# S5 layer: the copies that re-lay the activated output from group order to channel order move from the SP queue to the ACT queue

A Trainium2 kernel in raw Bass, reviewed for correctness before it was run.

## The reference

~~~python
import math
import jax, jax.numpy as jnp
from jax import lax
import numpy as np
D_MODEL = 1024
BATCH = 1
SEQ = 1024
DEPTH = 2
DEC_BATCH = 8
DEC_SEQ = 1
PAST_LEN = 8192
PAGE_SIZE = 128
N_MIXERS = 2
N_DN_LAYERS = (DEPTH + 1) // 2
N_S5_LAYERS = DEPTH // 2
DN_QK_HEADS = 8
DN_V_HEADS = 16
DN_HEAD_K = 128
DN_HEAD_V = 128
DN_KEY_DIM = DN_QK_HEADS * DN_HEAD_K
DN_VAL_DIM = DN_V_HEADS * DN_HEAD_V
DN_CONV_DIM = 2 * DN_KEY_DIM + DN_VAL_DIM
DN_CONV_W = 4
DN_CHUNK = 64
DN_IN_DIM = DN_CONV_DIM + DN_VAL_DIM + 2 * DN_V_HEADS
S5_GROUP = 16
S5_GROUPS = D_MODEL // S5_GROUP
S5_STATE = 64
FFN_HIDDEN = -(-(8 * D_MODEL) // (3 * 256)) * 256
EPS = 1e-6
kernel_name = 'hybrid_gdn_s5_decoder_step'
def rmsnorm(x, g):
    xf = x.astype(jnp.float32)
    y = xf * lax.rsqrt(jnp.mean(xf * xf, axis=-1, keepdims=True) + EPS) * g.astype(jnp.float32)
    return y.astype(x.dtype)
def l2norm(x):
    return x * lax.rsqrt(jnp.sum(x * x, axis=-1, keepdims=True) + EPS)
def short_conv(x, buf, w):
    L = x.shape[1]
    xp = jnp.concatenate([buf, x], axis=1)
    y = xp[:, 0:L] * w[0]
    for j in range(1, DN_CONV_W):
        y = y + xp[:, j:j + L] * w[j]
    return jax.nn.silu(y), xp[:, L:]
def gated_delta_chunked(q, k, v, beta, g, s0):
    bsz, L, H, dk = q.shape
    dv = v.shape[-1]
    C = DN_CHUNK
    n = L // C
    def to_chunks(t):
        t = t.reshape((bsz, n, C) + t.shape[2:])
        return jnp.moveaxis(t, (1, 2), (0, 3))
    qc, kc, vc, bc, gc = map(to_chunks, (q, k, v, beta, g))
    gc = jnp.cumsum(gc, axis=-1)
    incl = jnp.tril(jnp.ones((C, C), dtype=bool))
    strict = jnp.tril(jnp.ones((C, C), dtype=bool), k=-1)
    diff = gc[..., :, None] - gc[..., None, :]
    decay = jnp.exp(jnp.where(incl, diff, -jnp.inf))
    kb = kc * bc[..., None]
    lmat = jnp.where(strict, jnp.einsum('nbhid,nbhjd->nbhij', kb, kc) * decay, 0.0)
    eye = jnp.eye(C, dtype=q.dtype)
    rhs = jnp.concatenate([kb * jnp.exp(gc)[..., None], vc * bc[..., None]], axis=-1)
    sol = lax.linalg.triangular_solve(eye + lmat, rhs, left_side=True, lower=True, unit_diagonal=True)
    wc, uc = sol[..., :dk], sol[..., dk:]
    qk = jnp.einsum('nbhid,nbhjd->nbhij', qc, kc) * decay
    def step(S, xs):
        q_i, k_i, w_i, u_i, qk_i, g_i = xs
        v_new = u_i - jnp.einsum('bhck,bhkv->bhcv', w_i, S)
        o = (jnp.einsum('bhck,bhkv->bhcv', q_i * jnp.exp(g_i)[..., None], S)
             + jnp.einsum('bhij,bhjv->bhiv', qk_i, v_new))
        g_last = g_i[..., -1]
        k_dec = k_i * jnp.exp(g_last[..., None] - g_i)[..., None]
        S = S * jnp.exp(g_last)[..., None, None] + jnp.einsum('bhck,bhcv->bhkv', k_dec, v_new)
        return S, o
    s_final, oc = lax.scan(step, s0, (qc, kc, wc, uc, qk, gc))
    o = jnp.moveaxis(oc, (0, 3), (1, 2)).reshape(bsz, L, H, dv)
    return o, s_final
def gated_delta_recurrent(q, k, v, beta, g, s0):
    def step(S, xs):
        q_t, k_t, v_t, b_t, g_t = xs
        S = S * jnp.exp(g_t)[..., None, None]
        kv = jnp.einsum('bhkv,bhk->bhv', S, k_t)
        S = S + jnp.einsum('bhk,bhv->bhkv', k_t, (v_t - kv) * b_t[..., None])
        return S, jnp.einsum('bhkv,bhk->bhv', S, q_t)
    xs = tuple(jnp.moveaxis(t, 1, 0) for t in (q, k, v, beta, g))
    s_final, o = lax.scan(step, s0, xs)
    return jnp.moveaxis(o, 0, 1), s_final
def gated_deltanet(h, s0, conv0, w_in, conv_w, a_log, dt_bias, norm_g, w_out, chunked):
    bsz, L, _ = h.shape
    f32 = jnp.float32
    proj = (h @ w_in).astype(f32)
    o1 = DN_CONV_DIM
    o2 = o1 + DN_VAL_DIM
    o3 = o2 + DN_V_HEADS
    qkv, z, b, a = proj[..., :o1], proj[..., o1:o2], proj[..., o2:o3], proj[..., o3:]
    qkv_c, conv_new = short_conv(qkv, conv0.astype(f32), conv_w.astype(f32))
    q = qkv_c[..., :DN_KEY_DIM].reshape(bsz, L, DN_QK_HEADS, DN_HEAD_K)
    k = qkv_c[..., DN_KEY_DIM:2 * DN_KEY_DIM].reshape(bsz, L, DN_QK_HEADS, DN_HEAD_K)
    v = qkv_c[..., 2 * DN_KEY_DIM:].reshape(bsz, L, DN_V_HEADS, DN_HEAD_V)
    rep = DN_V_HEADS // DN_QK_HEADS
    q = jnp.repeat(l2norm(q), rep, axis=2) * (DN_HEAD_K ** -0.5)
    k = jnp.repeat(l2norm(k), rep, axis=2)
    beta = jax.nn.sigmoid(b)
    g = -jnp.exp(a_log.astype(f32)) * jax.nn.softplus(a + dt_bias.astype(f32))
    if chunked:
        o, s_new = gated_delta_chunked(q, k, v, beta, g, s0.astype(f32))
    else:
        o, s_new = gated_delta_recurrent(q, k, v, beta, g, s0.astype(f32))
    o = rmsnorm(o, norm_g) * jax.nn.silu(z.reshape(bsz, L, DN_V_HEADS, DN_HEAD_V))
    out = o.reshape(bsz, L, DN_VAL_DIM).astype(h.dtype) @ w_out
    return out.astype(h.dtype), s_new, conv_new
def s5_combine(e1, e2):
    a1r, a1i, b1r, b1i = e1
    a2r, a2i, b2r, b2i = e2
    return (a2r * a1r - a2i * a1i, a2r * a1i + a2i * a1r,
            a2r * b1r - a2i * b1i + b2r, a2r * b1i + a2i * b1r + b2i)
def s5_mixer(h, s0_re, s0_im, a_re, a_im, log_dt, b_re, b_im, c_re, c_im, d_skip, w_glu):
    f32 = jnp.float32
    bsz, L, _ = h.shape
    u = h.astype(f32).reshape(bsz, L, S5_GROUPS, S5_GROUP)
    a_re, a_im = a_re.astype(f32), a_im.astype(f32)
    dt = jnp.exp(log_dt.astype(f32))[:, None]
    mag = jnp.exp(a_re * dt)
    lb_re, lb_im = mag * jnp.cos(a_im * dt), mag * jnp.sin(a_im * dt)
    den = a_re * a_re + a_im * a_im
    n_re, n_im = lb_re - 1.0, lb_im
    f_re = (n_re * a_re + n_im * a_im) / den
    f_im = (n_im * a_re - n_re * a_im) / den
    b_re, b_im = b_re.astype(f32), b_im.astype(f32)
    bb_re = f_re[..., None] * b_re - f_im[..., None] * b_im
    bb_im = f_re[..., None] * b_im + f_im[..., None] * b_re
    bu_re = jnp.einsum('gpc,blgc->blgp', bb_re, u)
    bu_im = jnp.einsum('gpc,blgc->blgp', bb_im, u)
    ar = jnp.broadcast_to(lb_re, bu_re.shape)
    ai = jnp.broadcast_to(lb_im, bu_im.shape)
    pr, pi, sr, si = lax.associative_scan(s5_combine, (ar, ai, bu_re, bu_im), axis=1)
    s0_re = s0_re.astype(f32)[:, None]
    s0_im = s0_im.astype(f32)[:, None]
    st_re = sr + pr * s0_re - pi * s0_im
    st_im = si + pr * s0_im + pi * s0_re
    y = (jnp.einsum('gcp,blgp->blgc', c_re.astype(f32), st_re)
         - jnp.einsum('gcp,blgp->blgc', c_im.astype(f32), st_im)
         + d_skip.astype(f32).reshape(S5_GROUPS, S5_GROUP) * u)
    y = jax.nn.gelu(y.reshape(bsz, L, D_MODEL)).astype(h.dtype)
    pg = y @ w_glu
    out = pg[..., :D_MODEL] * jax.nn.sigmoid(pg[..., D_MODEL:])
    return out.astype(h.dtype), st_re[:, -1], st_im[:, -1]
def swiglu(h, w_in, w_out):
    gu = h @ w_in
    return (jax.nn.silu(gu[..., :FFN_HIDDEN]) * gu[..., FFN_HIDDEN:]) @ w_out
def trunk(x, dn_ssm0, dn_conv0, s5_re0, s5_im0, chunked,
          norm_mix_g, norm_ffn_g, final_norm_g,
          w_dn_in, dn_conv_w, dn_a_log, dn_dt_bias, dn_norm_g, w_dn_out,
          s5_a_re, s5_a_im, s5_log_dt, s5_b_re, s5_b_im, s5_c_re, s5_c_im, s5_d, w_s5_glu,
          w_ffn_in, w_ffn_out):
    dn_ssm, dn_conv, s5_re, s5_im = [], [], [], []
    for i in range(DEPTH):
        j = i // N_MIXERS
        hn = rmsnorm(x, norm_mix_g[i])
        if i % N_MIXERS == 0:
            out, s_new, c_new = gated_deltanet(hn, dn_ssm0[j], dn_conv0[j], w_dn_in[j], dn_conv_w[j],
                                               dn_a_log[j], dn_dt_bias[j], dn_norm_g[j], w_dn_out[j], chunked)
            dn_ssm.append(s_new)
            dn_conv.append(c_new)
        else:
            out, re_new, im_new = s5_mixer(hn, s5_re0[j], s5_im0[j], s5_a_re[j], s5_a_im[j], s5_log_dt[j],
                                           s5_b_re[j], s5_b_im[j], s5_c_re[j], s5_c_im[j], s5_d[j], w_s5_glu[j])
            s5_re.append(re_new)
            s5_im.append(im_new)
        x = x + out
        x = x + swiglu(rmsnorm(x, norm_ffn_g[i]), w_ffn_in[i], w_ffn_out[i]).astype(x.dtype)
    return (rmsnorm(x, final_norm_g), jnp.stack(dn_ssm), jnp.stack(dn_conv),
            jnp.stack(s5_re), jnp.stack(s5_im))
def setup_inputs(seed: int = 0) -> dict:
    key = jax.random.key(seed)
    ks = iter(jax.random.split(key, 32))
    f32 = jnp.float32
    def nrm(shape, scale):
        return scale * jax.random.normal(next(ks), shape, f32)
    def unif(shape, lo, hi):
        return jax.random.uniform(next(ks), shape, f32, minval=lo, maxval=hi)
    NA, NB = N_DN_LAYERS, N_S5_LAYERS
    dn_dt = jnp.exp(unif((NA, DN_V_HEADS), math.log(1e-3), math.log(1e-1)))
    n_idx = jnp.arange(S5_STATE, dtype=f32)
    return {
        'x_prompt': nrm((BATCH, SEQ, D_MODEL), 1.0),
        'x_sample': nrm((DEC_BATCH, DEC_SEQ, D_MODEL), 1.0),
        'state_dn_ssm': nrm((NA, DEC_BATCH, DN_V_HEADS, DN_HEAD_K, DN_HEAD_V), 0.5),
        'state_dn_conv': nrm((NA, DEC_BATCH, DN_CONV_W - 1, DN_CONV_DIM), 1.0),
        'state_s5_re': nrm((NB, DEC_BATCH, S5_GROUPS, S5_STATE), 0.1),
        'state_s5_im': nrm((NB, DEC_BATCH, S5_GROUPS, S5_STATE), 0.1),
        'norm_mix_g': 1.0 + nrm((DEPTH, D_MODEL), 0.02),
        'norm_ffn_g': 1.0 + nrm((DEPTH, D_MODEL), 0.02),
        'final_norm_g': 1.0 + nrm((D_MODEL,), 0.02),
        'w_dn_in': nrm((NA, D_MODEL, DN_IN_DIM), D_MODEL ** -0.5),
        'dn_conv_w': nrm((NA, DN_CONV_W, DN_CONV_DIM), DN_CONV_W ** -0.5),
        'dn_a_log': jnp.log(unif((NA, DN_V_HEADS), 1.0, 16.0)),
        'dn_dt_bias': dn_dt + jnp.log(-jnp.expm1(-dn_dt)),
        'dn_norm_g': 1.0 + nrm((NA, DN_HEAD_V), 0.02),
        'w_dn_out': nrm((NA, DN_VAL_DIM, D_MODEL), DN_VAL_DIM ** -0.5),
        's5_a_re': -0.5 + nrm((NB, S5_GROUPS, S5_STATE), 0.01),
        's5_a_im': math.pi * n_idx + nrm((NB, S5_GROUPS, S5_STATE), 0.01),
        's5_log_dt': unif((NB, S5_GROUPS), math.log(1e-3), math.log(1e-1)),
        's5_b_re': nrm((NB, S5_GROUPS, S5_STATE, S5_GROUP), (2 * S5_GROUP) ** -0.5),
        's5_b_im': nrm((NB, S5_GROUPS, S5_STATE, S5_GROUP), (2 * S5_GROUP) ** -0.5),
        's5_c_re': nrm((NB, S5_GROUPS, S5_GROUP, S5_STATE), S5_STATE ** -0.5),
        's5_c_im': nrm((NB, S5_GROUPS, S5_GROUP, S5_STATE), S5_STATE ** -0.5),
        's5_d': nrm((NB, D_MODEL), 1.0),
        'w_s5_glu': nrm((NB, D_MODEL, 2 * D_MODEL), D_MODEL ** -0.5),
        'w_ffn_in': nrm((DEPTH, D_MODEL, 2 * FFN_HIDDEN), D_MODEL ** -0.5),
        'w_ffn_out': nrm((DEPTH, FFN_HIDDEN, D_MODEL), FFN_HIDDEN ** -0.5),
    }
def reference(x_prompt, x_sample, state_dn_ssm, state_dn_conv, state_s5_re, state_s5_im,
              norm_mix_g, norm_ffn_g, final_norm_g,
              w_dn_in, dn_conv_w, dn_a_log, dn_dt_bias, dn_norm_g, w_dn_out,
              s5_a_re, s5_a_im, s5_log_dt, s5_b_re, s5_b_im, s5_c_re, s5_c_im, s5_d, w_s5_glu,
              w_ffn_in, w_ffn_out):
    weights = (norm_mix_g, norm_ffn_g, final_norm_g,
               w_dn_in, dn_conv_w, dn_a_log, dn_dt_bias, dn_norm_g, w_dn_out,
               s5_a_re, s5_a_im, s5_log_dt, s5_b_re, s5_b_im, s5_c_re, s5_c_im, s5_d, w_s5_glu,
               w_ffn_in, w_ffn_out)
    bp = x_prompt.shape[0]
    f32 = jnp.float32
    z_ssm = jnp.zeros((N_DN_LAYERS, bp, DN_V_HEADS, DN_HEAD_K, DN_HEAD_V), f32)
    z_conv = jnp.zeros((N_DN_LAYERS, bp, DN_CONV_W - 1, DN_CONV_DIM), f32)
    z_s5 = jnp.zeros((N_S5_LAYERS, bp, S5_GROUPS, S5_STATE), f32)
    y_prompt, dn_ssm_p, dn_conv_p, s5_re_p, s5_im_p = trunk(
        x_prompt, z_ssm, z_conv, z_s5, z_s5, True, *weights)
    y_sample, dn_ssm_s, dn_conv_s, s5_re_s, s5_im_s = trunk(
        x_sample, state_dn_ssm, state_dn_conv, state_s5_re, state_s5_im, False, *weights)
    return (y_prompt, y_sample, dn_ssm_p, dn_conv_p, s5_re_p, s5_im_p,
            dn_ssm_s, dn_conv_s, s5_re_s, s5_im_s)
_drawn_inputs = setup_inputs
def setup_inputs(seed=0):
    import zlib
    import numpy as np
    out = dict(_drawn_inputs(seed))
    spreads = {}
    factors = {'norm_ffn_g': 3.1,
     'final_norm_g': 8.061,
     'dn_norm_g': 4.467,
     's5_a_re': 15.783,
     's5_c_re': 8.0,
     's5_c_im': 8.0}
    for name, (base, spread) in spreads.items():
        noise = np.random.default_rng([zlib.crc32(name.encode()), seed]).standard_normal(out[name].shape)
        drawn = base * np.exp(spread * noise) if base else spread * noise
        out[name] = __import__('jax').numpy.asarray(drawn.astype(out[name].dtype))
    for name, factor in factors.items():
        out[name] = (out[name] * factor).astype(out[name].dtype)
    return out
~~~

## The kernel before

This version passed the check below.

Parts that the change does not touch are left out, as marked.

~~~python
import math
from contextlib import ExitStack
import itertools
import numpy as np
import concourse.bass as bass
from concourse import mybir
F32 = mybir.dt.float32
F32R = mybir.dt.float32r
ALU = mybir.AluOpType
AF = mybir.ActivationFunctionType
P = 128
D = 1024
KT = D // P
T = 1024
B = 8
N = T + B
NC3 = 3
NB = N // NC3
HQK, HV = 8, 16
CONVW = 4
FF = 2816
FT = FF // P
UW = KT * P
EPS = 1e-6
CH = 128
QCH = 2
NQ = T // CH // QCH
STEP = 8
NBLK = T // STEP
G16 = 16
NPAIR = 32
PQ = 4
SR = NPAIR // PQ
XC = NBLK + 1 + B
UC = XC + B
NF = FT // 2
UNITS_MIX, UNITS_FFN, UNITS_GLU = 8, 6, 2
N_UNITS = 1 + HQK * UNITS_MIX + 2 * (FT // 2) * UNITS_FFN + KT * UNITS_GLU
def build(nc, dr, plan):
    ctx = ExitStack()
    with ctx:
        def sb(name, shape, dt=F32, c=ctx):
            return c.enter_context(nc.sbuf_tensor(name, shape, dt))
        def sem(name):
            return ctx.enter_context(nc.semaphore(name))
# ... lines 46 to 58 left out
        ps = ctx.enter_context(nc.psum_tensor("ps", [P, 8, 512], F32))
# ... lines 60 to 79 left out
        kk_kept = sem("kk_kept")
        y_in = sem("y_in")
        rows_kept = sem("rows_kept")
        dec_in = [sem("dec_in0"), sem("dec_in1")]
# ... lines 84 to 218 left out
        LOGEXP = "natural_log_exp_and_others"
        RING = 6
# ... lines 221 to 248 left out
        def norm_blocks_act(a, ready=None):
# ... lines 250 to 255 left out
            for n in range(NC3):
                root(a, n)
                for kt in range(KT):
                    a.after("DVE", f"h{n}.{kt}")
                    a.go(nc.scalar.activation(hhi[:, kt, blk(n)], ring(nh, KT * n + kt), AF.Copy), f"hi{n}.{kt}")
                    if rest and (n == 0 or kt < 2):
                        square(a, *rest.pop(0), ready)
        def norm_blocks_dve(v, gi, ready=None):
            V = nc.vector
# ... lines 265 to 269 left out
            for k in range(NC3 * KT + 2):
                n, kt = divmod(k, KT)
                if n < NC3:
                    if k >= RING:
                        v.after("DVE", f"lo{(k - RING) // KT}.{(k - RING) % KT}")
                    v.after("ACT", f"rms{n}")
                    v.go(V.scalar_tensor_tensor(ring(nh, k), x[:, kt, blk(n)], gains[:, gi, kt:kt + 1], nr[:, blk(n)], ALU.mult, ALU.mult), f"h{n}.{kt}")
                if k >= 2:
                    n, kt = divmod(k - 2, KT)
                    v.after("ACT", f"hi{n}.{kt}")
                    v.go(V.tensor_tensor(hlo[:, kt, blk(n)], ring(nh, k - 2), hhi[:, kt, blk(n)].bitcast(F32), ALU.subtract), f"lo{n}.{kt}")
        def normed(p, n):
            p.after("DVE", f"lo{n}.{KT - 1}")
        eps_t = sb("eps_t", [P, 4])
        par = sb("par", [P, 3, NPAIR])
# ... lines 285 to 287 left out
        R = lambda k: sc[:, kept[k]] if k in kept else tsc[:, k]
# ... lines 289 to 296 left out
        LV, H, Z = 5, P // 2, P // 4
# ... lines 298 to 306 left out
        S = m_("S", [P, 2, P])
# ... lines 308 to 320 left out
        YY, ATT, DEC = (Y_0, Y_1), (ATT_0, ATT_1), (DEC_0, DEC_1)
# ... lines 322 to 324 left out
        TY = (TY_0, TY_1)
        NM = dwork[:, 4].rearrange("p a b -> p (a b)").rearrange("p (l j n) -> p l j n", l=4, n=Z)
# ... lines 327 to 378 left out
        def pro_dve(v):
            norm_blocks_dve(v, 0, lambda n, kt: v.e.wait_ge(in_x[n], 16) if (n, kt) in ((0, 1), (1, 0)) else None)
            V = nc.vector
# ... lines 382 to 420 left out
        keep_del = nc.dram_tensor("keep_del", (B, P), F32, kind="Internal").ap()
        keep_rows = nc.dram_tensor("keep_rows", (2, P, P), F32, kind="Internal").ap()
# ... lines 423 to 468 left out
        CONV = ["k", "q", "v0", "v1"]
        SLOTS = 12
        DENSE = (0, 1, 2, 3, 5, 6, 7)
        LP, LT, CB = 0, 1, 4
# ... lines 473 to 478 left out
        PIECE_SLOTS = ((0, 1, 2, 3, 4, 6, 9, 11), (0, 1, 4, 5, 9, 11), (0, 1, 4, 6, 11), (0, 1, 4, 5, 9))
        CHAIN_SLOT = {0: 0, 1: 1, 2: 2, 3: 3, 6: 4, 7: 5, 8: 6, 9: 7}
        CHAIN_SUMS = {0: 0, 4: 3, 6: 4, 10: 7}
        SAMPLE_QUAD = {0: 0, 2: 1}
# ... lines 483 to 497 left out
        def mix_pe(p):
# ... lines 499 to 566 left out
            def chain(i, q, k):
                g = f"{i}.{q}."
                c = k // 4
                Y, A = YY[q % 2], ATT[q % 2]
# ... lines 571 to 654 left out
            def fifth_level(i, q):
                gq = f"{i}.{q}."
                W = TY[q % 2]
# ... lines 658 to 673 left out
            def last_level(i, q):
                gq = f"{i}.{q}."
                Y = YY[q % 2]
# ... lines 677 to 689 left out
            def levels(i, q):
                gq = f"{i}.{q}."
                W = TY[q % 2]
# ... lines 693 to 743 left out
        def mix_act(a):
            A = nc.scalar
# ... lines 746 to 915 left out
        def mix_dve(v):
            V = nc.vector
# ... lines 918 to 974 left out
            def decay(i, q):
                g = f"{i}.{q}."
                v.e.wait_ge(dec_in[q % 2], 16 * (NQ // 2 * i + q // 2 + 1))
                for j in range(4):
                    c = QCH * q + j % 2
                    M = DEC[q % 2][:, j]
                    v.go(V.scalar_tensor_tensor(M, M, tg[:, 5, j // 2, c:c + 1], incl[:, :], ALU.subtract, ALU.min), g + "diff")
            def triangle(i, q):
# ... lines 983 to 988 left out
                M = DEC[q % 2]
# ... lines 990 to 998 left out
            def first_y(i, q):
                g = f"{i}.{q}."
                W, M = TY[q % 2], DEC[q % 2]
# ... lines 1002 to 1104 left out
            for i in range(HQK):
# ... lines 1106 to 1136 left out
                for q in range(NQ):
                    gq = f"{i}.{q}."
                    Y, W = YY[q % 2], TY[q % 2]
# ... lines 1140 to 1282 left out
        def ffn_dve(ph):
            def body(v):
                V = nc.vector
# ... lines 1286 to 1343 left out
        pwr = f_("pwr", [P, 2, 7, NPAIR])
        id2 = f_("id2", [32, G16])
        bq = f_("bq", [P, 2, PQ, G16])
        cq = f_("cq", [P, 2, PQ, G16])
        bbq = f_("bbq", [P, 2, PQ, G16])
        bbd = f_("bbd", [P, 2, PQ, 2 * G16])
        cp = f_("cp", [P, 2, PQ, 9, G16])
        bp = f_("bp", [P, 2, PQ, G16, STEP])
        t1 = n_r[:, 0:PQ * 9 * G16].rearrange("p (q k c) -> p q k c", q=PQ, k=9)
        ee = f_("ee", [P, 2, PQ, NBLK])
        wt = f_("wt", [P, 2, PQ, P])
        kk = f_("kk", [32, PQ, (2 * STEP - 1) * G16])
        kd_ = f_("kd", [32, PQ, G16])
        ahi = f_("ahi", [P, 2, 2, N], F32R)
        alo = f_("alo", [P, 2, 2, N], F32R)
        ffc.close()
        tmp = n_r[:, 0:2 * PQ * NBLK].rearrange("p (a q n) -> p a q n", a=2, q=PQ)
        TCP, TWT = 2 * PQ * 9 * G16, 2 * PQ * P
        TABW = TCP + TWT + 2 * PQ * P
# ... lines 1363 to 1372 left out
        tab1 = s_("tab1", [P, TABW])
        yg = s_("yg", [P, 2 * PQ, XC])
        s5c.close()
        EEW, HSW = 2 * PQ * NBLK, STEP * UC
        CHW = TABW - TWT
# ... lines 1378 to 1388 left out
        wtl = [t_[0].rearrange("p (a q n) -> p a q n", a=2, q=PQ) for t_ in tabs5]
        cpl = [t_[1][:, 0:TCP].rearrange("p (a q k c) -> p a q k c", a=2, q=PQ, c=G16) for t_ in tabs5]
        htl = [t_[1][:, TCP:CHW].rearrange("p (g n) -> p g n", n=P) for t_ in tabs5]
        yl = ab[:, :, :].rearrange("p a n -> p (a n)")[:, 0:STEP * XC]
        yl3 = yl.rearrange("p (j n) -> p j n", n=XC)
        r1 = sg[:, 0, 0:2 * PQ * NBLK].rearrange("p (a q n) -> p a q n", a=2, q=PQ)
        r2 = sg[:, 1, 0:2 * PQ * NBLK].rearrange("p (a q n) -> p a q n", a=2, q=PQ)
        keep_tab = nc.dram_tensor("keep_tab", (SR, P, TABW), F32, kind="Internal").ap()
        keep_ee = nc.dram_tensor("keep_ee", (SR, P, 2, PQ, NBLK), F32, kind="Internal").ap()
        keep_ht = keep_tab[:, :, TCP + TWT:TABW].rearrange("r (c j) (q g n) -> r j g c q n", j=STEP, g=2, n=P)
        KP = (STEP - 1) * G16
        def rnd(a_, r):
            return a_[..., r * PQ:(r + 1) * PQ]
        def table_dve(v, f):
            V = nc.vector
            C1, C2, C3 = 6.28125, 0.0019350051879882812, 2 * math.pi - 6.28125 - 0.0019350051879882812
            if f == 0:
                for dst, shift in ((3, 0.0), (4, math.pi / 2)):
# ... lines 1407 to 1413 left out
                    yield v.spend(190, V.tensor_scalar(R(dst), R(6), -math.pi * (1 - 1e-7), None, ALU.max), "red")
                yield v.spend(190, V.tensor_tensor(id2[:, :], ident[0:32, 0:G16], ident[0:32, G16:32], ALU.add))
                yield v.spend(190, V.memset(bbd[:, :, :, :], 0.0))
                yield v.spend(190, V.memset(kk[:, :, 0:KP], 0.0), "kz")
# ... lines 1418 to 1472 left out
            if 0 <= r - 1 < SR:
                e_ = r - 1
                dd = dskip[:, e_].unsqueeze(2).to_broadcast([32, PQ, G16])
                yield v.spend(224, V.tensor_tensor(kd_[:, :, :], id2[:, :].unsqueeze(1).to_broadcast([32, PQ, G16]), dd, ALU.mult))
                v.after("ACT", f"kk{e_}")
                yield v.spend(224, V.tensor_tensor(kk[:, :, KP:KP + G16], kk[:, :, KP:KP + G16], kd_[:, :, :], ALU.add), f"dd{e_}")
            if 0 <= r < SR:
                v.e.wait_ge(bc_in, 32 * r + 32)
                if r:
                    v.e.wait_ge(cp_kept, 16 * r)
                    v.after("PE", f"K{r - 1}")
                fr = rnd(R(14), r).unsqueeze(2).to_broadcast([P, PQ, G16])
                fi = rnd(R(15), r).unsqueeze(2).to_broadcast([P, PQ, G16])
                ta = t1[:, :, 0, :]
                yield v.spend(224, V.tensor_tensor(ta, bq[:, 0], fr, ALU.mult))
# ... lines 1488 to 1492 left out
                for g2 in range(2):
                    h = slice(64 * g2, 64 * g2 + 64)
                    yield v.spend(224, V.tensor_copy(bbd[h, :, :, G16 * g2:G16 * g2 + G16], bbq[h]))
                c4 = [cq[:, c].unsqueeze(2).to_broadcast([P, PQ, 9, G16]) for c in range(2)]
                l4 = [rnd(lam[:, c], r).rearrange("p k q -> p q k").unsqueeze(3).to_broadcast([P, PQ, 9, G16]) for c in range(2)]
                fl = lambda a_: a_.rearrange("p q k c -> p (q k c)")
                yield v.spend(736, V.tensor_tensor(t1[:, :, :, :], c4[0], l4[0], ALU.mult))
# ... lines 1500 to 1503 left out
                yield v.spend(736, V.scalar_tensor_tensor(fl(cp[:, 1]), fl(cp[:, 1]), -1.0, fl(t1[:, :, :, :]), ALU.mult, ALU.subtract), f"cp{r}")
                b4 = [bbq[:, c].unsqueeze(3).to_broadcast([P, PQ, G16, STEP]) for c in range(2)]
                m4 = [rnd(lamr[:, c], r).rearrange("p k q -> p q k").unsqueeze(2).to_broadcast([P, PQ, G16, STEP]) for c in range(2)]
                t8 = n_r[:, 0:PQ * P].rearrange("p (q c k) -> p q c k", q=PQ, k=STEP)
                yield v.spend(672, V.tensor_tensor(t8, b4[0], m4[0], ALU.mult))
# ... lines 1509 to 1513 left out
        def cmul(v, ore, oim, ar, ai, br, bi, ta, tb):
            V = nc.vector
# ... lines 1516 to 1522 left out
        def unit_(v, re, im):
            V = nc.vector
# ... lines 1525 to 1532 left out
            for c in range(2):
                b = take("ACT", f"wt{r}.{c}")
                for pi in range(PQ):
                    ins = nc.tensor.transpose(ps[:, b, pi * P:(pi + 1) * P], bp[:, c, pi].rearrange("p a b -> p (a b)"), ident[:, :])
                p.go(ins, f"wt{r}.{c}")
            b = take("ACT", f"kk{r}")
            for pi in range(PQ):
                for c in range(2):
                    ins = nc.tensor.matmul(ps[0:32, b, pi * P:(pi + 1) * P], bbd[:, c, pi], cp[:, c, pi, 0:STEP].rearrange("p a b -> p (a b)"), start=c == 0, stop=c == 1)
            p.go(ins, f"K{r}")
        def table_act_start(a, f):
            A = nc.scalar
            r = f - 4
            if 0 <= r < SR:
                a.after("DVE", f"dd{r}")
                for j in range(STEP):
                    for g2 in range(2):
                        A.dma_start(keep_ht[r, j, g2], kk[G16 * g2:G16 * g2 + G16, :, KP - G16 * j:KP - G16 * j + P]).then_inc(kk_kept, 16)
            r = f - 2
            if 0 <= r < SR:
                if r:
                    a.after("DVE", f"bp{r - 1}")
                A.dma_start(bq[:, :, :, :], dr["b"][r]).then_inc(bc_in, 16)
                A.dma_start(cq[:, :, :, :], dr["c"][r]).then_inc(bc_in, 16)
        def table_act_drain(a, r):
            A = nc.scalar
            if r:
                a.e.wait_ge(wt_kept, 16 * r)
                a.e.wait_ge(kk_kept, 32 * STEP * r)
            else:
                a.after("DVE", "kz")
            for c in range(2):
                a.after("PE", f"wt{r}.{c}")
                a.go(A.activation(wt[:, c].rearrange("p a b -> p (a b)"), ps[:, a.bank(f"wt{r}.{c}"), :], AF.Copy), f"wt{r}.{c}")
            a.after("PE", f"K{r}")
            a.do(A.activation(kk[:, :, KP:KP + P], ps[0:32, a.bank(f"kk{r}"), :].rearrange("p (q n) -> p q n", n=P), AF.Copy), f"kk{r}")
            A.dma_start(keep_tab[r, :, 0:TWT], wt[:, :, :, :].rearrange("p a q n -> p (a q n)")).then_inc(wt_kept, 16)
            a.after("DVE", f"cp{r}")
            A.dma_start(keep_tab[r, :, TWT:TWT + TCP], cp[:, :, :, :, :].rearrange("p a q k c -> p (a q k c)")).then_inc(cp_kept, 16)
        def s5_powers(s, r):
            s.e.dma_start(ees5[r], keep_ee[r]).then_inc(tab_in[r], 16)
        def s5_tables(s, r):
            sp = s.e
            sp.dma_start(tabs5[r][0], keep_tab[r, :, 0:TWT]).then_inc(wt_in[r], 16)
            sp.dma_start(tabs5[r][1], keep_tab[r, :, TWT:TABW]).then_inc(tab_in[r], 16)
        def s5_early(s):
            sp = s.e
            s.begin("ffn0", 0)
            s.after("PE", f"u{NF - 1}.1.{NC3 - 1}")
            s.begin("s5", 0)
            sp.wait_ge(ee_kept, 16 * 3)
            sp.wait_ge(cp_kept, 16 * 3)
            sp.wait_ge(wt_kept, 16 * 3)
            sp.wait_ge(kk_kept, 32 * STEP * 3)
            for r in range(3):
                s5_tables(s, r)
                s5_powers(s, r)
        def s5_sync(s, more_weights):
            sp = s.e
            s.begin("s5", 0)
            def inputs(r):
                if r >= 3:
                    s.after("PE", f"y{r - 3}.1")
                s.after("DVE", f"hs{r}")
                for g in range(2 * PQ):
                    sp.dma_start(uu[r % 3][:, g, :], hs[r % 2][G16 * g:G16 * (g + 1), :, :]).then_inc(uu_in[r], 16)
            def samples(r):
                if r >= 2:
                    s.after("PE", f"y{r - 2}.1")
                    s.after("DVE", f"xp{r - 2}")
                    s.after("POOL", f"sto{r - 2}")
                sp.dma_start(xp[r % 2][:, :, :, NBLK + 1:XC], dr["s5i"][r]).then_inc(xp_in[r], 16)
            for who in ("PE", "ACT", "DVE"):
                s.until(who, plan.get((who, "ffn00.end"), 1))
            sp.wait_ge(ee_kept, 16 * SR)
            sp.wait_ge(cp_kept, 16 * SR)
            sp.wait_ge(wt_kept, 16 * SR)
            sp.wait_ge(kk_kept, 32 * STEP * SR)
            inputs(0)
            s.after("POOL", "zero")
            samples(0)
            samples(1)
            inputs(1)
            s5_tables(s, 3)
            s5_powers(s, 3)
            inputs(2)
            s5_tables(s, 4)
            more_weights()
            for r in range(SR):
                if 3 <= r + 2 < SR:
                    inputs(r + 2)
                if r == 1:
                    s.after("DVE", "xp0")
                    s5_powers(s, 4)
                if 5 <= r + 2 < SR:
                    s.after("DVE", f"xp{r - 1}")
                    if r + 2 == SR - 1:
                        s.after("DVE", f"hs{KT - 1}")
                    s5_tables(s, r + 2)
                    s5_powers(s, r + 2)
                s.after("ACT", f"ge{r}")
                if r:
                    s.after("ACT", f"hi{r - 1}")
                    s.after("DVE", f"lo{r - 1}")
                for j in range(STEP):
                    sp.dma_start(yl3[:, j, :], yg[G16 * j:G16 * (j + 1), :, :]).then_inc(y_in, 16)
                if r + 2 < SR:
                    samples(r + 2)
                s.after("POOL", f"sto{r}")
                sp.dma_start(dr["s5o"][r], sto[r % 2][:, :, :, :]).then_inc(s5_out[r % 2], 16)
        def s5_pool(g):
            G = nc.gpsimd
            g.begin("s5", 0)
            for who in ("PE", "ACT", "DVE"):
                g.until(who, plan.get((who, "ffn00.end"), 1))
            g.e.wait_ge(ee_kept, 16 * SR)
            g.e.wait_ge(cp_kept, 16 * SR)
            g.e.wait_ge(wt_kept, 16 * SR)
            g.e.wait_ge(kk_kept, 32 * STEP * SR)
            for o in range(2):
                g.go(G.memset(xp[o][:, :, :, 0], 0.0), "zero")
            def sample_states(r):
                o = r % 2
                lr, li = (rnd(lam[:, c, 1], r).unsqueeze(2).to_broadcast([P, PQ, B]) for c in range(2))
                sr, si = xp[o][:, 0, :, NBLK + 1:XC], xp[o][:, 1, :, NBLK + 1:XC]
                g.after("ACT", f"vv{r}")
                g.e.wait_ge(xp_in[r], 16)
                if r >= 2:
                    g.e.wait_ge(s5_out[o], 16 * (r // 2))
                for c, (m0, m1, o_) in enumerate(((sr, si, ALU.subtract), (si, sr, ALU.add))):
                    g.do(G.tensor_tensor(sml[:, 0], m0, lr, ALU.mult))
                    g.do(G.tensor_tensor(sml[:, 1], m1, li, ALU.mult))
                    g.do(G.tensor_tensor(sml[:, 0], sml[:, 0], sml[:, 1], o_))
                    g.do(G.tensor_tensor(sto[o][:, c, :, 1:1 + B], sml[:, 0], vv[:, c, :, XC:UC], ALU.add), f"smp{r}")
            sample_states(0)
            for r in range(SR):
                if r + 1 < SR:
                    sample_states(r + 1)
                g.after("DVE", f"xp{r}")
                for c in range(2):
                    g.do(G.tensor_copy(sto[r % 2][:, c, :, 0], xp[r % 2][:, c, :, NBLK]), f"sto{r}")
            g.end()
        def s5_dve(v):
            V = nc.vector
            for k in range(2):
                v.go(V.memset(hs[k][:, :, NBLK:UC], 0.0), "hz")
            def scaled(kt):
                if kt >= 2:
                    v.e.wait_ge(uu_in[kt - 2], 16 * 2 * PQ)
                else:
                    v.after("DVE", "hz")
                ho = hs[kt % 2]
                i0 = x[:, kt, 0:T].rearrange("p (c j) -> p c j", j=STEP)
                i1 = n_r[:, 0:T].rearrange("p (c j) -> p c j", j=STEP)
                v.go(V.scalar_tensor_tensor(ho[:, :, 0:NBLK].rearrange("p j c -> p c j"), i0, gains[:, 2, kt:kt + 1], i1, ALU.mult, ALU.mult))
                v.go(V.scalar_tensor_tensor(ho[:, 0, NBLK + 1:XC], x[:, kt, T:N], gains[:, 2, kt:kt + 1], n_r[:, T:N], ALU.mult, ALU.mult))
                v.go(V.scalar_tensor_tensor(ho[:, STEP - 1, XC:UC], x[:, kt, T:N], gains[:, 2, kt:kt + 1], n_r[:, T:N], ALU.mult, ALU.mult), f"hs{kt}")
            def low(r):
                v.after("ACT", f"hi{r}")
                if r == 1:
                    v.after("PE", "y1.1")
                yt = yl3[:, :, 0:NBLK].rearrange("p j c -> p c j")
                lt = hlo[:, r, 0:T].rearrange("p (c j) -> p c j", j=STEP)
                ht_ = hhi[:, r, 0:T].bitcast(F32).rearrange("p (c j) -> p c j", j=STEP)
                v.go(V.tensor_tensor(lt, yt, ht_, ALU.subtract))
                v.go(V.tensor_tensor(hlo[:, r, T:N], yl3[:, 0, NBLK + 1:XC], hhi[:, r, T:N].bitcast(F32), ALU.subtract), f"lo{r}")
            for kt in range(5):
                scaled(kt)
            for r in range(SR):
                o = r % 2
                v.after("ACT", f"vv{r}")
                v.e.wait_ge(tab_in[r], 32)
                vr, vi = vv[:, 0, :, 0:NBLK], vv[:, 1, :, 0:NBLK]
                er, ei = ees5[r][:, 0], ees5[r][:, 1]
                v.go(V.tensor_tensor(r1[:, 0], vr, er, ALU.mult))
                v.go(V.tensor_tensor(r2[:, 0], vi, ei, ALU.mult), f"m{r}.0")
                v.go(V.tensor_tensor(r1[:, 1], vi, er, ALU.mult))
                v.go(V.tensor_tensor(r2[:, 1], vr, ei, ALU.mult), f"m{r}.1")
                v.after("DVE", f"m{r}.0")
                v.go(V.tensor_tensor(r1[:, 0], r1[:, 0], r2[:, 0], ALU.add), f"s{r}.0")
                v.after("DVE", f"m{r}.1")
                v.go(V.tensor_tensor(r1[:, 1], r1[:, 1], r2[:, 1], ALU.subtract), f"s{r}.1")
                if r >= 2:
                    low(r - 2)
                for c in range(2):
                    v.after("DVE", f"s{r}.{c}")
                    for pi in range(PQ):
                        m8 = R(19)[:, r * PQ + pi:r * PQ + pi + 1].to_broadcast([P, NBLK])
                        v.go(V.tensor_tensor_scan(r1[:, c, pi], m8, r1[:, c, pi], 0.0, ALU.mult, ALU.add), f"scan{r}.{c}")
                if r >= 2:
                    v.after("PE", f"y{r - 2}.1")
                    v.after("POOL", f"sto{r - 2}")
                xr, xi = xp[o][:, 0, :, 1:NBLK + 1], xp[o][:, 1, :, 1:NBLK + 1]
                v.after("DVE", f"scan{r}.0")
                v.go(V.tensor_tensor(xr, r1[:, 0], er, ALU.mult))
                v.go(V.tensor_tensor(r2[:, 1], r1[:, 0], ei, ALU.mult), f"b{r}.0")
                v.after("DVE", f"scan{r}.1")
                v.go(V.tensor_tensor(xi, r1[:, 1], er, ALU.mult))
                v.go(V.tensor_tensor(r2[:, 0], r1[:, 1], ei, ALU.mult), f"b{r}.1")
                v.after("DVE", f"b{r}.1")
                v.go(V.tensor_tensor(xi, xi, r2[:, 1], ALU.add))
                v.go(V.tensor_tensor(xr, xr, r2[:, 0], ALU.subtract), f"xp{r}")
                if 5 <= r + 4 < KT:
                    scaled(r + 4)
                v.after("DVE", f"xp{r}")
            low(SR - 2)
            low(SR - 1)
        def glu_bank(j, n):
            return (3 * j + n + 6) % 8
        def s5_pe(p):
            def inner(r):
                p.e.wait_ge(wt_in[r], 16)
                p.e.wait_ge(uu_in[r], 16 * 2 * PQ)
                if r:
                    p.after("ACT", f"vv{r - 1}")
                if r >= 2:
                    p.after("ACT", f"ge{r - 2}")
                for c in range(2):
                    for pi in range(PQ):
                        for g2 in range(2):
                            h = slice(64 * g2, 64 * g2 + 64)
                            b, k = (c, pi) if pi < 3 else (2, c)
                            ins = nc.tensor.matmul(ps[h, b, k * UC:(k + 1) * UC], wtl[r][:, c, pi, h], uu[r % 3][:, 2 * pi + g2, :], start=True, stop=True)
                    p.go(ins, f"vv{r}.{c}")
            def outer(r):
                o = r % 2
                p.e.wait_ge(tab_in[r], 32)
                p.e.wait_ge(xp_in[r], 16)
                p.after("DVE", f"xp{r}")
                if r:
                    p.after("ACT", f"ge{r - 1}")
                acc = lambda g2, pi: ps[:, 3 + g2, pi * XC:(pi + 1) * XC] if pi < 3 else ps[:, 2, 2 * UC:2 * UC + XC] if g2 else ps[:, 5, 0:XC]
                def state(pi, c, g2):
                    h = slice(64 * g2, 64 * g2 + 64)
                    nc.tensor.matmul(acc(g2, pi), cpl[r][h, c, pi, 1:9].rearrange("p k c -> p (k c)"), xp[o][h, c, pi, :], start=c == 0, stop=False)
                def lags(pi, g2):
                    g = 2 * pi + g2
                    p.go(nc.tensor.matmul(acc(g2, pi), htl[r][:, g, :], uu[r % 3][:, g, 0:XC], start=False, stop=True), f"y{r}.{g2}", f"z{r}" if pi == 3 else None)
                for pi in range(3):
                    for c in range(2):
                        for g2 in range(2):
                            state(pi, c, g2)
                    for g2 in range(2):
                        lags(pi, g2)
                for g2 in range(2):
                    if g2 and r + 1 < SR:
                        p.after("ACT", f"vv{r + 1}")
                    for c in range(2):
                        state(3, c, g2)
                    lags(3, g2)
            def ahead(j, n, kts):
                s = wait_weights(p, unit("glu", 0, j))
                for kt in kts:
                    p.after("ACT", f"hi{kt}")
                    p.after("DVE", f"lo{kt}")
                    w_h = whi[:, s, kt * P:(kt + 1) * P]
                    w_l = wlo[:, s, kt * P:(kt + 1) * P]
                    for q, (w, a_) in enumerate(((w_h, hhi), (w_h, hlo), (w_l, hhi))):
                        ins = nc.tensor.matmul(ps[:, glu_bank(j, n), 0:NB], w, a_[:, kt, blk(n)], start=kt == 0 and q == 0, stop=False)
                p.go(ins, f"ahead{j}.{n}")
            inner(0)
            for r in range(SR):
                if r + 1 < SR:
                    inner(r + 1)
                outer(r)
                if r >= 3:
                    for n in range(2):
                        ahead(0, n, (r - 3,))
            for n in range(2):
                ahead(0, n, (KT - 3,))
            p.after("ACT", f"vv{SR - 1}")
            ahead(0, 2, range(KT - 2))
            ahead(1, 0, range(KT - 2))
            p.after("ACT", f"ge{SR - 1}")
            for n in (1, 2):
                ahead(1, n, range(KT - 2))
            for j in range(2):
                for n in range(NC3):
                    ahead(j, n, (KT - 2,))
        def s5_act(a):
            A = nc.scalar
            def inner(r):
                o = r % 2
                if r:
                    a.after("DVE", f"s{r - 1}.1")
                    a.after("POOL", f"smp{r - 1}")
                for c in range(2):
                    a.after("PE", f"vv{r}.{c}")
                    a.go(A.activation(vv[:, c, 0:3], ps[:, c, 0:3 * UC].rearrange("p (a b) -> p a b", b=UC), AF.Copy), f"vv{r}")
                a.go(A.activation(vv[:, :, 3], ps[:, 2, 0:2 * UC].rearrange("p (a b) -> p a b", b=UC), AF.Copy), f"vv{r}")
            def outer(r):
                if r:
                    a.e.wait_ge(y_in, 16 * STEP * r)
                d4 = yg[:, :, :].rearrange("p (q g) n -> p q g n", g=2)
                a.after("PE", f"z{r}")
                for g2 in range(2):
                    a.go(A.activation(d4[:, 0:3, g2], ps[:, 3 + g2, 0:3 * XC].rearrange("p (a b) -> p a b", b=XC), AF.Gelu_apprx_tanh), f"ge{r}")
                for g2, at in enumerate((ps[:, 5, 0:XC], ps[:, 2, 2 * UC:2 * UC + XC])):
                    a.go(A.activation(yg[:, 6 + g2], at, AF.Gelu_apprx_tanh), f"ge{r}")
            def high(r):
                a.e.wait_ge(y_in, 16 * STEP * (r + 1))
                yt = yl3[:, :, 0:NBLK].rearrange("p j c -> p c j")
                a.go(A.activation(hhi[:, r, 0:T].rearrange("p (c j) -> p c j", j=STEP), yt, AF.Copy))
                a.do(A.activation(hhi[:, r, T:N], yl3[:, 0, NBLK + 1:XC], AF.Copy), f"hi{r}")
            inner(0)
            for r in range(SR):
                if r + 1 < SR:
                    inner(r + 1)
                outer(r)
                if r:
                    high(r - 1)
            high(SR - 1)
        def glu_pe(p):
            free = [None] * 8
            k = 6
            def take(drain):
                nonlocal k
                b = k % 8
                if free[b] is not None:
                    p.after(*free[b])
                free[b] = drain
                k += 1
                return b
            kt = KT - 1
            for j, (name, drain) in enumerate((("a", ("DVE", "ab")), ("b", ("ACT", "sig")))):
                s = wait_weights(p, unit("glu", 0, j))
                for n in range(NC3):
                    out = ps[:, take((drain[0], f"{drain[1]}0.{n}")), 0:NB]
                    w_h = whi[:, s, kt * P:(kt + 1) * P]
                    w_l = wlo[:, s, kt * P:(kt + 1) * P]
                    for q, (w, a_) in enumerate(((w_h, hhi), (w_h, hlo), (w_l, hhi))):
                        ins = nc.tensor.matmul(out, w, a_[:, kt, blk(n)], start=False, stop=q == 2)
                    p.go(ins, f"{name}0.{n}")
                plan[("PE", f"unit{unit('glu', 0, j)}")] = p.n
            for m in range(1, KT):
                project(p, unit("glu", m, 0), lambda n: take(("DVE", f"ab{m}.{n}")), f"a{m}.")
                project(p, unit("glu", m, 1), lambda n: take(("ACT", f"sig{m}.{n}")), f"b{m}.")
        def glu_act(a):
            k = 9
            for m in range(KT):
                for n in range(NC3):
                    a.after("PE", f"b{m}.{n}")
                    if m >= 1:
                        a.after("DVE", f"ab{m - 1}.{n}")
                    a.go(nc.scalar.activation(rf["sg"][:, 0, blk(n)], ps[:, k % 8, 0:NB], AF.Sigmoid), f"sig{m}.{n}")
                    k += 1
                k += 3
        def glu_dve(v):
            V = nc.vector
            k = 6
            for m in range(KT):
                for n in range(NC3):
                    v.after("ACT", f"sig{m}.{n}")
                    if m >= 1:
                        v.after("DVE", f"x{m - 1}.{n}")
                    v.go(V.tensor_tensor(rf["ab"][:, 0, blk(n)], ps[:, k % 8, 0:NB], rf["sg"][:, 0, blk(n)], ALU.mult), f"ab{m}.{n}")
                    k += 1
                k += 3
                for n in range(NC3):
                    v.after("DVE", f"ab{m}.{n}")
                    v.go(V.tensor_tensor(x[:, m, blk(n)], x[:, m, blk(n)], rf["ab"][:, 0, blk(n)], ALU.add), f"x{m}.{n}")
        PH = [("prolog", 1), ("mix", 1), ("ffn0", 1), ("s5", 1), ("glu", 1), ("ffn1", 1)]
        nothing = lambda e: None
        base_nrm = (nsq, nr, nh)
        block = ctx.enter_context(nc.Block())
        def program(who, eng, table):
            nonlocal nsq, nr, nh
            E = Eng(who, eng)
            for ph, cnt in PH:
                if ph == "prolog":
                    nsq, nr, nh = base_nrm
                else:
                    nsq, nr, nh = n_sq, n_r, n_h
                for i in range(cnt):
                    E.begin(ph, i)
                    table[ph](E)
                    E.end()
                    E.meet()
        @block.sync
        def _(sp):
            for k, (dst, src) in enumerate(((gains, "gains"), (alog, "alog"), (cw, "cw"), (ng, "ng"), (par, "par"))):
                sp.dma_start(dst[tuple([slice(None)] * len(dst.shape))], dr[src]).then_inc(in_par, 16)
            sp.dma_start(dskip[:, :, :], dr["d"].rearrange("(q m) k -> m k q", m=32), allow_slow_non_contiguous=True).then_inc(in_par, 16)
            for n in range(NC3):
                sp.dma_start(x[:, :, blk(n)], dr["x"][:, :, blk(n)]).then_inc(in_x[n], 16)
            def weights(k0, k1):
                for k in range(k0, k1):
                    if k >= 2:
                        sp.wait_ge(w_split, k - 1)
                    sp.dma_start(wraw[:, k % 2, :], dr["w"][stream[k]]).then_inc(w_loaded[k % 2], 16)
            E = Eng("SP", sp)
            E.begin("mix", 0)
            done = 0
            for i in range(HQK + 1):
                k = 4 if i == 0 else place[unit("mix", 0, 5)] + 5 if i == 1 else place[unit("mix", i - 2, 7)] + 3
                weights(done, k)
                done = k
                mix_rows(E, i)
            weights(done, glu0)
            S = Eng("SP", sp)
# ... lines 1933 to 1937 left out
        def _(pool):
            G = nc.gpsimd
# ... lines 1940 to 2002 left out
def _shapes():
    return {
        "x": (P, KT, N), "w": (N_UNITS, P, UW), "gains": (P, 5, KT), "alog": (P, 2, HV), "cw": (P, HQK, 4, CONVW),
        "ng": (P, 1), "cin": (HQK, P, 4, 3, B), "sin": (HQK, P, 2 * B, P), "par": (P, 3, NPAIR),
        "b": (SR, P, 2, PQ, G16), "c": (SR, P, 2, PQ, G16), "s5i": (SR, P, 2, PQ, B), "d": (P, KT),
    }, {
        "y": (P, KT, N), "sp": (HQK, P, 2, P), "sout": (HQK, P, 2 * B, P), "cpo": (HQK, P, 4, 3),
        "cso": (HQK, P, 4, 3, B), "s5o": (SR, P, 2, PQ, 1 + B),
    }
def program(nc, plan):
    ins, outs = _shapes()
    dr = {k: nc.dram_tensor("in_" + k, s, F32, kind="ExternalInput").ap() for k, s in ins.items()}
    dr |= {k: nc.dram_tensor("out_" + k, s, F32, kind="ExternalOutput").ap() for k, s in outs.items()}
    dr |= {k: nc.dram_tensor("scr_" + k, (D, N), F32, kind="Internal").ap() for k in ("us", "ys")}
    build(nc, dr, plan)
def kernel(**inp):
    import concourse.bacc as _bacc
    from concourse.bass_utils import run_bass_kernel_spmd as _run
    I = {k: np.asarray(v) for k, v in inp.items()}
    A = {}
# ... lines 2023 to 2044 left out
    ffn(0)
    w_glu = I["w_s5_glu"][0].reshape(KT, 2 * PQ, G16, 2 * D).transpose(0, 2, 1, 3).reshape(D, 2 * D)
    for m in range(KT):
        units.append(proj_unit(w_glu, m * P))
# ... lines 2049 to 2100 left out
~~~

## The change

After the GELU, each S5 round's output sits in `yg` in group order and must be re-laid into `yl3` by eight DMAs before it is split into `hhi` and `hlo`. The change issues these DMAs from the ACT queue, right behind the activations that fill `yg`, instead of from SP. SP then no longer stops for `ge{r}` in its loop and can run ahead with tables, sample states and state outputs. The guards travel with the copies: the previous round's `hi` and `lo` readers must have finished with `yl3`, and this round's `ge` must have completed.

~~~diff
--- before.py
+++ after.py
@@ -1629,14 +1629,8 @@
                     if r + 2 == SR - 1:
                         s.after("DVE", f"hs{KT - 1}")
                     s5_tables(s, r + 2)
                     s5_powers(s, r + 2)
-                s.after("ACT", f"ge{r}")
-                if r:
-                    s.after("ACT", f"hi{r - 1}")
-                    s.after("DVE", f"lo{r - 1}")
-                for j in range(STEP):
-                    sp.dma_start(yl3[:, j, :], yg[G16 * j:G16 * (j + 1), :, :]).then_inc(y_in, 16)
                 if r + 2 < SR:
                     samples(r + 2)
                 s.after("POOL", f"sto{r}")
                 sp.dma_start(dr["s5o"][r], sto[r % 2][:, :, :, :]).then_inc(s5_out[r % 2], 16)
@@ -1828,8 +1822,14 @@
                 for g2 in range(2):
                     a.go(A.activation(d4[:, 0:3, g2], ps[:, 3 + g2, 0:3 * XC].rearrange("p (a b) -> p a b", b=XC), AF.Gelu_apprx_tanh), f"ge{r}")
                 for g2, at in enumerate((ps[:, 5, 0:XC], ps[:, 2, 2 * UC:2 * UC + XC])):
                     a.go(A.activation(yg[:, 6 + g2], at, AF.Gelu_apprx_tanh), f"ge{r}")
+                if r:
+                    a.after("ACT", f"hi{r - 1}")
+                    a.after("DVE", f"lo{r - 1}")
+                a.after("ACT", f"ge{r}")
+                for j in range(STEP):
+                    A.dma_start(yl3[:, j, :], yg[G16 * j:G16 * (j + 1), :, :]).then_inc(y_in, 16)
             def high(r):
                 a.e.wait_ge(y_in, 16 * STEP * (r + 1))
                 yt = yl3[:, :, 0:NBLK].rearrange("p j c -> p c j")
                 a.go(A.activation(hhi[:, r, 0:T].rearrange("p (c j) -> p c j", j=STEP), yt, AF.Copy))
~~~

## The check

The check is the build for the chip, then a run in the instruction-level simulator with its race detector on. The run must end, and the outputs must be finite and agree with the reference within bounds. The ways it can end:

A. it passes
B. a data race: two accesses to the same memory (SBUF, PSUM or DRAM) that nothing orders, a PSUM bank conflict among them
C. a semaphore race: a wait that different increments can meet, or an increment or clear that is not ordered with a wait and can change what the wait sees
D. deadlock or hang: instructions wait on each other for ever, whether the build finds the cycle, the simulator stops, or the run times out
E. NaN or inf turns up in an output or on the way
F. wrong values: finite, but they differ from the reference by more than the check allows
G. a read of memory that was never written or still holds another tile's data, or an access out of bounds
H. the build refuses the kernel: no space, an operand or instruction that the hardware rules do not allow, or a check of the builder such as low-precision accumulation
I. the chip stops the program with an error

## The review, before the run

**Guards of the moved copies (least trust).** `yl3` is a single buffer. ACT `high(r)` and DVE `low(r)` read round r from it, and the copies of round r+1 overwrite it. The guards `a.after("ACT", f"hi{r - 1}")` and `a.after("DVE", f"lo{r - 1}")` name the right readers. On SP they were harmless, because SP produces neither event.

On ACT they sit in a stream that itself produces `hi{r-1}`. The `s5_act` loop runs `inner(r + 1)`, then `outer(r)`, then `if r: high(r - 1)`. The moved block is at the end of `outer(r)`, so it comes before `high(r - 1)`.

ACT stream, trip by trip:
- `inner(0)`.
- r = 0: `inner(1)`; `outer(0)` writes `ge0`. There is no hi/lo guard. It waits for `ge0` and issues eight copies, so `y_in` reaches 8 × 16 = 128. `high` is skipped.
- r = 1: `inner(2)`; `outer(1)` waits for `y_in` ≥ 128, which is met, and writes `ge1`. It then waits for `hi0`. The only instruction that posts `hi0` is in `high(0)`, the next call in the same stream. ACT waits for its own future.

The second guard closes a cycle by itself, so dropping or eliding same-engine waits would not help. `lo0` comes from `low(0)` in DVE's trip r = 2, which starts with `v.after("ACT", f"hi{r}")`, that is, `hi0`. ACT waits for DVE `lo0`, DVE waits for ACT `hi0`, and `hi0` lies behind ACT's wait.

The names offer no escape. The norm code uses `hi{n}.{kt}`, a different name. The plan already resolves forward references for SP, so `hi0` resolves to its real, later count. The wait cannot travel with the DMA either: the Trainium skill's DMA page says that DMA engines do not wait on semaphores and that the issuing sequencer waits before dispatch. The wait therefore blocks everything behind it on ACT.

**Spread of the stall.** PE finishes `outer(1)`, since `vv2` was drained before `outer(1)` on ACT. In its r = 2 trip PE can issue `inner(3)`, but `outer(2)` needs `xp2`. DVE stops in `low(0)` before the scan that feeds `xp2`. SP stops in `samples(4)` at `y2.1`, and POOL stops at `smp3` or `sto2`. Nothing can release `hi0`.

**Could anything fail earlier?**
- `yl3` aliases `ab`, which the FFN used. The first copy follows PE `z0`, which follows DVE `xp0` in the s5 phase, so DVE's FFN work is behind it. Safe.
- `yg` is written by ACT, and `a.after("ACT", f"ge{r}")` orders the DMA read after completion. The next write to `yg` waits for `y_in` ≥ 128·r. Safe.
- `y_in` now receives increments only from ACT: 128 per round, each wait is a multiple of 128, and ACT waits for the earlier rounds' whole count before it issues a later round's copies. Safe.
- SP lost its `ge{r}` wait, which also implied that PE had finished the round. `samples(r + 2)` still waits for `y{r}.1`, `xp{r}` and `sto{r}`, and `inputs(r + 2)` waits for `y{r - 1}.1`. `s5_powers(s, 4)` keeps its own `xp0` wait. The later table reloads at r ≥ 3 are never reached.
- The `s5o` store still waits for `sto{r}`. Safe.
- PSUM: `inner(2)` on PE needs `ge0` and `vv1`, and `outer(1)` needs `ge0` and later `vv2`. All are posted. Unchanged.
- Shapes, dtypes and arithmetic are unchanged. The copy is fp32 to fp32 with the same access patterns, and ACT already issues DMAs elsewhere in the kernel.

A working order would run `high(r - 1)` before the guards. The `lo{r-1}` guard would also need checking against DVE's order, because `low(r - 1)` stands in DVE trip r + 1, behind a wait for `vv{r+1}`. `inner(r + 1)` on ACT does supply that before `outer(r)`.

Chances: A 2%, B 2%, C 1%, D 93%, E 0.3%, F 0.5%, G 0.5%, H 0.5%, I 0.2%.

Forecast: D.

## The result

The version deadlocked.

~~~text
DeadlockException: Deadlock detected!
simulate(): machine quiescent with 50 timeline(s) still parked — deadlock:
  core 0 I-12367: parked on SemWait { wait: SyncWait { sync_type: semaphore, id: 163, ant_name: Some("act_steps"), wait_mode: sem_ge_imm, wait_value: Some(1517), wait_reg: None }, receive_overhead_ns: 7 }
  core 0 I-12368: parked on DeviceAcquire { device: Engine { engine: DVE, component: WAIT_STAGE }, role: OTHER, parts: DeviceParts { mask: 65535, mode: 0 } }
  core 0 I-12370: parked on DeviceAcquire { device: Engine { engine: DVE, component: WAIT_STAGE }, role: OTHER, parts: DeviceParts { mask: 65535, mode: 0 } }
  core 0 I-12371: parked on DeviceAcquire { device: Engine { engine: DVE, component: WAIT_STAGE }, role: OTHER, parts: DeviceParts { mask: 65535, mode: 0 } }
  core 0 I-12372: parked on DeviceAcquire { device: Engine { engine: DVE, component: WAIT_STAGE }, role: OTHER, parts: DeviceParts { mask: 65535, mode: 0 } }
  core 0 I-12373: parked on DeviceAcquire { device: Engine { engine: DVE, component: WAIT_STAGE }, role: OTHER, parts: DeviceParts { mask: 65535, mode: 0 } }
  core 0 I-12375: parked on DeviceAcquire { device: Engine { engine: DVE, component: WAIT_STAGE }, role: OTHER, parts: DeviceParts { mask: 65535, mode: 0 } }
  core 0 I-12376: parked on DeviceAcquire { device: Engine { engine: DVE, component: WAIT_STAGE }, role: OTHER, parts: DeviceParts { mask: 65535, mode: 0 } }
  core 0 I-12377: parked on DeviceAcquire { device: Engine { engine: DVE, component: WAIT_STAGE }, role: OTHER, parts: DeviceParts { mask: 65535, mode: 0 } }
  core 0 I-1826: parked on SemWait { wait: SyncWait { sync_type: semaphore, id: 163, ant_name: Some("act_steps"), wait_mode: sem_ge_imm, wait_value: Some(1520), wait_reg: None }, receive_overhead_ns: 8 }
  core 0 I-32378: parked on DeviceAcquire { device: Engine { engine: PE, component: WAIT_STAGE }, role: OTHER, parts: DeviceParts { mask: 65535, mode: 0 } }
  core 0 I-32378: parked on SemWait { wait: SyncWait { sync_type: semaphore, id: 164, ant_name: Some("dve_steps"), wait_mode: sem_ge_imm, wait_value: Some(3591), wait_reg: None }, receive_overhead_ns: 29 }
  core 0 I-32379: parked on DeviceAcquire { device: Engine { engine: PE, component: WAIT_STAGE }, role: OTHER, parts: DeviceParts { mask: 65535, mode: 0 } }
  core 0 I-32380: parked on DeviceAcquire { device: Engine { engine: PE, component: WAIT_STAGE }, role: OTHER, parts: DeviceParts { mask: 65535, mode: 0 } }
[cut]
~~~

## The repair

A later version passed the same check. Against the failing version:

~~~diff
--- before.py
+++ after.py
@@ -1824,29 +1824,33 @@
                 for g2, at in enumerate((ps[:, 5, 0:XC], ps[:, 2, 2 * UC:2 * UC + XC])):
                     a.go(A.activation(yg[:, 6 + g2], at, AF.Gelu_apprx_tanh), f"ge{r}")
                 if r:
                     a.after("ACT", f"hi{r - 1}")
                     a.after("DVE", f"lo{r - 1}")
                 a.after("ACT", f"ge{r}")
                 for j in range(STEP):
                     A.dma_start(yl3[:, j, :], yg[G16 * j:G16 * (j + 1), :, :]).then_inc(y_in, 16)
             def high(r):
+                if r == 3:
+                    a.after("DVE", "b4.1")
+                if r == 4:
+                    a.after("PE", "z5")
                 a.e.wait_ge(y_in, 16 * STEP * (r + 1))
                 yt = yl3[:, :, 0:NBLK].rearrange("p j c -> p c j")
                 a.go(A.activation(hhi[:, r, 0:T].rearrange("p (c j) -> p c j", j=STEP), yt, AF.Copy))
                 a.do(A.activation(hhi[:, r, T:N], yl3[:, 0, NBLK + 1:XC], AF.Copy), f"hi{r}")
             inner(0)
             for r in range(SR):
                 if r + 1 < SR:
                     inner(r + 1)
-                outer(r)
                 if r:
                     high(r - 1)
+                outer(r)
             high(SR - 1)
         def glu_pe(p):
             free = [None] * 8
             k = 6
             def take(drain):
                 nonlocal k
                 b = k % 8
                 if free[b] is not None:
                     p.after(*free[b])
~~~

## Which parts matter

Each of these was run through the same check:

- only the part of the repair at lines 1833 to 1833 (from `a.e.wait_ge(y_in, 16 * STEP * (r + 1))`) of the failing version: deadlocked, as before
- only the part of the repair at lines 1841 to 1844 (from `outer(r)`) of the failing version: failed with a data race ("RaceCondition: Single-core race (core 0) / WRITE(hhi) without proper synchronization with prior op READ(hraw) which is DVE instruction #3638, but this WRITE is only synchronized with DVE instructions through #3627. / Prior Instruction I-12470 : DVE TensorTensor wait:S[dve_steps]>=3635 out=[dt.float32@xp0_set+549:[[1096, 128], [137, 4], [1, 128]]] in=[dt.float32@sg_set+512:[[2064, 128], [1, 512]], dt.float32@hraw_set+3200:[[16512, 128], [1, 512]]] op=AluOpType.mult  update:S[dve_steps]++1")

## Why

**Fault.** The change put these lines at the end of ACT's `outer(r)`:

`a.after("ACT", f"hi{r - 1}")`
`a.after("DVE", f"lo{r - 1}")`

`hi{r-1}` is posted only by the last line of `high(r - 1)`. In the failing loop that call stands after `outer(r)`: `inner(r + 1)`, `outer(r)`, then `if r: high(r - 1)`. On trip r = 0 there is no guard, and the copies take `y_in` to 8 × 16 = 128. On trip r = 1 ACT runs `inner(2)` and the four GELUs of `ge1`, then reaches the `hi0` wait inside `outer(1)`. The holder, `high(0)`, comes later in the same stream, so ACT waits for its own future.

The second guard points the same way. `lo0` comes from DVE's `low(0)` on its trip r = 2, which begins by waiting for `hi0`. On SP both guards were sound, because ACT was free to go on to `high(0)`.

**The message.** Behind the stop, ACT's next steps are two activations of `high(0)`, then three of `inner(3)`. If each counts one, `vv3` lies three above `hi0`. The printed waits on `act_steps` are 1517 and 1520. This fits DVE I-12367 standing at `hi0` in `low(0)`, with the DVE instructions queued behind it. It also fits I-1826 being POOL at `vv3` in `sample_states(3)`. PE's I-32378 waits for `dve_steps` 3591, which fits `xp2` in `outer(2)`. ACT's own wait is not in the printed part of the list.

**Repair.** The swap, `high(r - 1)` before `outer(r)`, removes the cycle. `high(0)` needs only `y_in` ≥ 128, which `outer(0)` already issued. `hi0` is then posted before the guard. DVE can reach `low(0)`, because `inner(2)` posted `vv2` earlier on ACT, so `lo0` comes too. Run alone, the swap no longer deadlocked but raced, so it is a real cure for the deadlock but not a whole repair.

The race is a cost of the new order. Before, `high(r - 1)` followed `outer(r)`, whose wait for `z{r}` put PE's round r, and therefore DVE's `xp{r}`, ahead of the write into `hhi`. After the swap that cover is gone. Count DVE from `xp2` = 3591:
- `scaled(6)` gives 3594.
- Round 3 has 6 + 2 + 8 + 6 steps, which gives 3616.
- `scaled(7)` gives 3619.
- In round 4, six steps give 3625, `low(2)` gives 3627 and the eight scans give 3635.
- The third step after the scans is 3638.

That step is `v.go(V.tensor_tensor(xi, r1[:, 1], er, ALU.mult))`. It matches the message's #3638, its wait of 3635, and an output into `xp0_set`. The limit of #3627 is `lo2`, ACT's highest DVE guard up to there, from `outer(3)`; the `s4.1` wait of `inner(5)` comes later in the stream but is only 3625. So `high(3)` writes `hhi` while DVE still reads round 4's `er`, which the message places in `hraw`.

`a.after("DVE", "b4.1")` restores that order: `b4.1` is the step after #3638 and the last read of round 4's `er` and `ei`. This is a real ordering and does not merely silence the check. `a.after("PE", "z5")` gives `high(4)` the wait it used to inherit from `outer(5)`. No run separates it from the `b4.1` line, and the layout that would show which bytes it protects is left out.

The guards in `high` alone still deadlocked, so they do not cure the cycle. Whether dropping only the ACT self-wait would still hang through `lo0` was not run; the code says it would.

## On a chip

On a chip the kernel would hang too: ACT would wait on a count that only its own later instructions can raise, with DVE, PE and POOL stuck behind it. This rests on the code and on the Trainium skill's "Debugging Trainium Hangs", which names unsatisfiable semaphore waits as a cause of hangs that end in a runtime timeout; no chip run is shown.

## The review in hindsight

The review was right. The deciding step was to write ACT's stream out in order and find that the only poster of `hi0` is "the next call in the same stream". It then closed the second path through `lo0` and DVE's `low(0)`, so that eliding same-engine waits could not save the version. The forecast of PE at `xp2` and DVE at `low(0)` fits the printed waits.

One loose point is in the spread: "POOL stops at `smp3` or `sto2`". In code order `sample_states(3)` precedes `sto2`, and it begins with `g.after("ACT", f"vv{r}")`. `vv3` lies behind ACT's stop, so that wait is the place, and 1520 = 1517 + 3 agrees.

The suggested cure, "run `high(r - 1)` before the guards", leaves open whether that means before or after the `z{r}` wait. Before all of `outer(r)`, it loses the order between `hhi` and round r's table reads, which is the race the partial run found. The sharing of `hhi` and `hraw` is declared in lines left out, but that the move drops the `z{r}` wait was readable.

## What to carry to other kernels

When work and its guards move to another engine's queue, look up for each guard which engine posts the event and where. If the new queue posts it, the post must stand earlier in that stream, and a guard on another engine must not lead back to a later post of this one. When a call is then moved earlier to break the cycle, list the waits it used to inherit from the code before it: here the swap alone turned the deadlock into a data race, and the version that passed added explicit waits to the moved call.
